# A change to a kernel

A Trainium2 kernel in Tile for eight cores. Each change is traced through the code before it is run; then its result is given, and at the end why.

## The inputs

From the reference program:

~~~python
D_MODEL = 2048
BATCH = 1
SEQ = 256
DEPTH = 1
HEAD_DIM = 64
A_HEADS = 16
A_KV_HEADS = 4
A_WINDOW = 128
A_BLOCK = 128
B_HEADS = 8
B_BLOCK = 256
B_TOPK = 3
B_QCHUNK = 32
C_HEADS = 8
C_LATENT = 128
IDX_HEADS = 8
IDX_DIM = 32
C_TOPK_MAX = 256
C_QCHUNK = 128
REL_BUCKETS = 32
REL_MAX_DIST = 2048
N_ATTN_HEADS = A_HEADS + B_HEADS + C_HEADS
PEER_HEADS = 8
PEER_KEYS = 128
PEER_N = PEER_KEYS * PEER_KEYS
PEER_QDIM = 256
PEER_TOPK = 16
PEER_TCHUNK = 128
EPS = 1e-6
NEG = -1e30
IN_SPLITS = (A_HEADS * HEAD_DIM, A_KV_HEADS * HEAD_DIM, A_KV_HEADS * HEAD_DIM,
             B_HEADS * HEAD_DIM, B_HEADS * HEAD_DIM, B_HEADS * HEAD_DIM,
             C_HEADS * HEAD_DIM, C_LATENT, IDX_HEADS * IDX_DIM, IDX_DIM, IDX_HEADS,
             D_MODEL, D_MODEL, D_MODEL)
IN_COLS = sum(IN_SPLITS)
kernel_name = "hybrid_gated_swa_moba_dsa_peer"
_drawn_inputs = setup_float32
def setup_float32(seed: int = 0) -> dict:
    key = jax.random.key(0)
    ks = jax.random.split(key, 18)
    def nrm(k, shape, scale):
        return jax.random.normal(k, shape, jnp.float32) * scale
    L = DEPTH
    return {
        "x": nrm(ks[0], (BATCH, SEQ, D_MODEL), 1.0),
        "rel_bias": nrm(ks[1], (REL_BUCKETS, N_ATTN_HEADS), 0.5),
        "g_mix": 1.0 + nrm(ks[2], (L, D_MODEL), 0.02),
        "w_in": nrm(ks[3], (L, D_MODEL, IN_COLS), D_MODEL ** -0.5),
        "a_sinks": nrm(ks[4], (L, A_HEADS), 0.5),
        "c_lat_gain": 1.0 + nrm(ks[5], (L, C_LATENT), 0.02),
        "c_w_uk": nrm(ks[6], (L, C_LATENT, C_HEADS, HEAD_DIM), C_LATENT ** -0.5),
        "c_w_uv": nrm(ks[7], (L, C_LATENT, C_HEADS, HEAD_DIM), C_LATENT ** -0.5),
        "w_br_a": nrm(ks[8], (L, A_HEADS * HEAD_DIM, D_MODEL), (A_HEADS * HEAD_DIM) ** -0.5),
        "w_br_b": nrm(ks[9], (L, B_HEADS * HEAD_DIM, D_MODEL), (B_HEADS * HEAD_DIM) ** -0.5),
        "w_br_c": nrm(ks[10], (L, C_HEADS * HEAD_DIM, D_MODEL), (C_HEADS * HEAD_DIM) ** -0.5),
        "w_out": nrm(ks[11], (L, D_MODEL, D_MODEL), D_MODEL ** -0.5),
        "g_ffn": 1.0 + nrm(ks[12], (L, D_MODEL), 0.02),
        "peer_w_q": nrm(ks[13], (L, D_MODEL, PEER_HEADS * PEER_QDIM), D_MODEL ** -0.5),
        "peer_sub_keys": nrm(ks[14], (L, PEER_HEADS, 2, PEER_KEYS, PEER_QDIM // 2), (PEER_QDIM // 2) ** -0.5),
        "peer_u": nrm(ks[15], (L, PEER_N, D_MODEL), D_MODEL ** -0.5),
        "peer_v": nrm(ks[16], (L, PEER_N, D_MODEL), 0.25),
        "g_final": 1.0 + nrm(ks[17], (D_MODEL,), 0.02),
    }
def setup_float32(seed=0):
    import zlib
    import numpy as np
    out = dict(_drawn_inputs(seed))
    spreads = {}
    factors = {'a_sinks': 23.462, 'c_lat_gain': 5.347, 'g_ffn': 10.319, 'g_final': 7.969}
    for name, (base, spread) in spreads.items():
        noise = np.random.default_rng([zlib.crc32(name.encode()), seed]).standard_normal(out[name].shape)
        drawn = base * np.exp(spread * noise) if base else spread * noise
        out[name] = __import__('jax').numpy.asarray(drawn.astype(out[name].dtype))
    for name, factor in factors.items():
        out[name] = (out[name] * factor).astype(out[name].dtype)
    return out
def setup_inputs():
    return {k: jnp.asarray(v).astype(jnp.bfloat16) for k, v in setup_float32(0).items()}
~~~

## The kernel

This version passes the check below. Parts that the changes do not touch are left out, as marked.

~~~python
import math
import numpy as np
import ml_dtypes
from concourse import bass, mybir
BF = mybir.dt.bfloat16
F32 = mybir.dt.float32
U32 = mybir.dt.uint32
ALU = mybir.AluOpType
AF = mybir.ActivationFunctionType
AX = mybir.AxisListType
ALLC = ("core_a", "core_b", "hbm")
GRP = [list(range(8))]
NEG = -1e30
EPS = 1e-6
def input_shard_spec():
    return {
# ... lines 17 to 19 left out
        "w_br_a": (None, None, ALLC),
        "w_br_b": (None, None, ALLC),
        "w_br_c": (None, None, ALLC),
# ... lines 23 to 35 left out
def _const_tables():
    bf = ml_dtypes.bfloat16
    cb = np.zeros((128, 128 * 3 + 512 + 512), np.float32)
    cb[:, 0:128] = np.eye(128)
    cb[:, 128:256] = np.eye(128)[::-1]
    cb[:, 256:384] = 2.0 * np.eye(128)
    for u in range(512):
        d = 255 - u
        if d >= 0:
            cb[_bucket(d), 384 + u] = 1.0
        else:
            cb[32, 384 + u] = NEG
        if d >= 128:
            cb[33, 384 + u] = NEG
    for r in range(4):
        for p in range(32):
            cb[p, 896 + r * 128 + 32 * r + p] = 1.0
# ... lines 53 to 60 left out
    caus = np.where(np.arange(256)[None, :] <= np.arange(256)[:, None], 0.0, NEG).astype(np.float32)
    sel = np.concatenate([eye, caus], axis=1)
    lanes = np.arange(128, dtype=np.float32)[None, :]
    io = np.repeat(np.arange(128), 32)[None, :].astype(bf)
    return cb.astype(bf), cf, eye, caus, lanes, io
def kernel(tc, ins, outs):
# ... lines 67 to 71 left out
    eye_d = nc.inline_tensor(eye_np, name="tab_eye")
    caus_d = nc.inline_tensor(caus_np, name="tab_caus")
# ... lines 74 to 76 left out
    def exchange(items):
        with tc.collective(replica_groups=GRP, shared_outs=[o for o, *_ in items], sems=1) as cc:
            (recv,) = cc.sems
            n = 0
            for o, i, kind, pat in items:
                n += cc.remote_dma_broadcast_einops(o, i, remote_sem=recv, **{kind: pat})
            cc.wait_inc(recv, n, acquire=[o for o, *_ in items])
    P0 = tc.sbuf_pool(name="p0", bufs=1)
    p0 = P0.__enter__()
    psc = tc.psum_pool(name="ps", bufs=1)
    ps = psc.__enter__()
    def ptr(nm="tr"):
        return ps.tile([128, 1024], BF, name=nm, tag="tr", bufs=2)
    def pmm(nm="mm"):
        return ps.tile([128, 512], F32, name=nm, tag="mm", bufs=3)
    def psm(nm="sm"):
        return ps.tile([128, 512], F32, name=nm, tag="sm", bufs=3)
# ... lines 94 to 100 stand in the diff
    gate = [None]
    def ld(dst, src, depth=4):
        i = nc.sync.dma_start(out=dst, in_=src)
        if len(flight) >= depth:
            tc.add_manual_dep(i.ins, flight[-depth].ins.name, DEP, reason="pace")
        if gate[0] is not None:
            tc.add_manual_dep(i.ins, gate[0].ins.name, DEP, reason="gate")
            gate[0] = None
        flight.append(i)
    def after(i):
        gate[0] = i
    x = p1.tile([128, 2, 2048], BF, name="x", tag="x")
    xv = ins["x"].rearrange("b (a p) d -> p (b a) d", p=128)
    cb = p0.tile([128, 1408], BF, name="cb")
    gv = p0.tile([18, 128], BF, name="gv")
    nc.scalar.dma_start(out=cb[:, 0:128], in_=cb_d[:, 0:128])
    ld(x[:, :, 0:1024], xv[:, :, 0:1024])
    nc.scalar.dma_start(out=gv[0:16, :], in_=ins["g_mix"].rearrange("l (k p) -> (l k) p", p=128))
    ld(x[:, :, 1024:2048], xv[:, :, 1024:2048])
    nc.scalar.dma_start(out=gv[16:18, :], in_=ins["g_ffn"].rearrange("l (k p) -> (l k) p", p=128))
    spid = nc.sync.partition_id()
    identb, antib, twoI = cb[:, 0:128], cb[:, 128:256], cb[:, 256:384]
    oh = cb[0:33, 384:896]
    cf = p0.tile([128, 256], F32, name="cf")
    selsum, hmask, iota16, identf = cf[:, 0:32], cf[:, 32:48], cf[:, 48:64], cf[:, 128:256]
    win = ins["w_in"].rearrange("l (k p) c -> p (l k) c", p=128)
    kcol = spid // 2 * 64
    def wcols(dst, width, col):
        ld(dst, win[:, :, bass.ds(col, width)])
    widx = p1.tile([128, 16, 53], BF, name="widx", tag="widx")
    wcols(widx[:], 53, spid * 53 + 3584)
    relo = p0.tile([33, 4], BF, name="relo")
    nc.vector.memset(relo[32:33, :], 1.0)
    rb = ins["rel_bias"]
    ld(relo[0:32, 0:2], rb[:, bass.ds(spid * 2, 2)])
    ld(relo[0:32, 2:3], rb[:, bass.ds(spid + 16, 1)])
    ld(relo[0:32, 3:4], rb[:, bass.ds(spid + 24, 1)])
    ld(cb[0:33, 384:1408], cb_d[0:33, 384:1408])
    ld(cf[:], cf_d[:, :])
    w3 = p1.tile([128, 16, 128], BF, name="wqbqc", tag="wqbqc")
# ... lines 141 to 152 stand in the diff
    wbrbc = p1.tile([128, 8, 256], BF, name="wbrbc")
    wq = p0.tile([128, 16, 256], BF, name="wq")
    UT = [p0.tile([128, 8, 16, 128], BF, name="UT%d" % b, tag="uv%d" % b) for b in range(2)]
    uns = {}
    def uload(i):
        uns[i] = p0.tile([128, 2048], BF, name="un", tag="un", bufs=3)
        ld(uns[i][:], uv[:, i, :])
    def u_steps(i, engs="VA"):
        for hf in range(2):
            pt = ptr("put")
            for k8 in range(8):
                k = hf * 8 + k8
                nc.tensor.transpose(pt[:, k8 * 128:k8 * 128 + 128], uns[i][:, k * 128:k * 128 + 128], identb)
                if k8 % 2:
                    yield
            dst = UT[i // 8][:, i % 8, hf * 8:hf * 8 + 8, :].rearrange("p a b -> p (a b)")
            if engs[hf] == "V":
                nc.vector.tensor_copy(dst, pt[:])
            else:
                nc.scalar.activation(dst, pt[:], AF.Copy)
    def utrans(i, engs="VA"):
        for _ in u_steps(i, engs):
            pass
    def rsqrt_mean(dst, src, n, w):
        tmp = p0.tile([128, w], F32, name="rstmp")
        nc.vector.tensor_scalar(tmp[:], src, 1.0 / n, EPS, op0=ALU.mult, op1=ALU.add)
        nc.gpsimd.tensor_tensor(dst, tmp[:], epsr[:, 0:w], ALU.pow)
    def row_broadcast(src, nm):
        dg = p0.tile([128, 2, 128], F32, name="dg" + nm)
        for a in range(2):
            nc.vector.tensor_scalar(dg[:, a, :], identf, src[:, a:a + 1], None, op0=ALU.mult)
        pb = psm("pb" + nm)
        nc.tensor.matmul(pb[:, 0:256], lhsT=onesf[:], rhs=dg[:].rearrange("p a c -> p (a c)"), start=True, stop=True)
        rbc = p0.tile([128, 256], F32, name="rbc" + nm)
        nc.scalar.activation(rbc[:], pb[:, 0:256], AF.Copy)
        return rbc
    fillq = []
    def fill(n):
        while n > 0 and fillq:
            if next(fillq[0], 0) == 0:
                fillq.pop(0)
            else:
# ... lines 195 to 209 stand in the diff
    pix = [psm("pix%d" % a) for a in range(2)]
    pj3 = pmm("pj3")
    def xt(q):
        pt = ptr("pxt")
        for k4 in range(4):
            for a in range(2):
                nc.tensor.transpose(pt[:, k4 * 256 + a * 128:k4 * 256 + a * 128 + 128], x[:, a, (4 * q + k4) * 128:(4 * q + k4 + 1) * 128], identb)
        for k4 in range(4):
            k = 4 * q + k4
            src = pt[:, k4 * 256:k4 * 256 + 256]
            nc.scalar.activation(xh[:, k, :], src, AF.Copy, scale=gT[:, k:k + 1])
            nc.vector.scalar_tensor_tensor(xl[:, k, :], src, gT[:, k:k + 1], xh[:, k, :], op0=ALU.mult, op1=ALU.subtract)
    def pixq(q):
        for k in range(4 * q, 4 * q + 4):
            for a in range(2):
                for half, src in enumerate((xh, xl)):
                    nc.tensor.matmul(pix[a][:, 0:53], lhsT=src[:, k, a * 128:(a + 1) * 128], rhs=widx[:, k, :],
                                     start=half == 0 and k == 0, stop=half == 1 and k == 15)
    def pj3q(q):
        for k in range(4 * q, 4 * q + 4):
# ... lines 230 to 288 stand in the diff
    wcols(wg[1][:], 256, spid * 256 + 6056)
    skn = p0.tile([128, 2, 128], BF, name="skn")
    ld(skn[:], ins["peer_sub_keys"].rearrange("l h a k d -> k (l h a) d"))
    iotaI = p0.tile([128, 16], F32, name="iotaI")
# ... lines 293 to 316 stand in the diff
    vsbt = p1.tile([128, 2, 128], BF, name="vsbt")
    def proj_steps(w, width, nm, done):
        p = pmm("pj" + nm)
        for k in range(16):
            nc.tensor.matmul(p[0:width, 0:256], lhsT=w[:, k, 0:width], rhs=xh[:, k, :], start=k == 0, stop=k == 15)
            yield 1
        done(p)
    def v_steps():
        p = pmm("pjv")
        for a in range(2):
            for k in range(16):
                nc.tensor.matmul(p[:, a * 128:a * 128 + 128], lhsT=xh[:, k, a * 128:(a + 1) * 128], rhs=w5[:, k, :], start=k == 0, stop=k == 15)
# ... lines 329 to 352 stand in the diff
        nc.tensor.transpose(pk[0:32, a * 128:a * 128 + 128], idxv[:, a, 384:416], identf)
    nc.vector.tensor_copy(ikT[:], pk[0:32, 0:256])
    iqT = p1.tile([32, 8, 32], F32, name="iqT")
    pq = psm("piq")
    for h in range(8):
        for a in range(2):
            nc.tensor.matmul(pq[0:32, h * 32:h * 32 + 32], lhsT=idxv[:, a, 128 + 32 * h:160 + 32 * h], rhs=sel[:, a, :], start=a == 0, stop=a == 1)
    nc.scalar.activation(iqT[:].rearrange("p h q -> p (h q)"), pq[0:32, 0:256], AF.Copy)
    pw = psm("piw")
    for a in range(2):
        nc.tensor.matmul(pw[:, 0:8], lhsT=sel4[:, a, :, :].rearrange("p h q -> p (h q)"), rhs=idxv[:, a, 416:424], start=a == 0, stop=a == 1)
    iwp = p1.tile([128, 2], F32, name="iwp")
    iwj = p1.tile([128, 2, 8], F32, name="iwj")
    for g in range(2):
        nc.vector.tensor_tensor_reduce(out=iwj[:, g, :], in0=pw[:, 0:8], in1=hmask[:, g * 8:g * 8 + 8], scale=1.0, scalar=0.0,
                                       op0=ALU.mult, op1=ALU.add, accum_out=iwp[:, g:g + 1])
    rl = p1.tile([128, 2, 256], F32, name="rl", tag="rl")
    pl = []
    for g in range(2):
# ... lines 372 to 404 stand in the diff
    rz = p1.tile([128, 8], F32, name="rz")
    ske = p1.tile([128, 4], F32, name="ske")
    def scores(hd, qt):
        s = psm("ps%d%d" % (hd, qt))
        n = 128 * (qt + 1)
        sv = s[:, 0:n]
        qs = slice(qt * 128, qt * 128 + 128)
        nc.tensor.matmul(sv, lhsT=antib, rhs=toep[:, hd, 256 - n:256], start=True, stop=False)
        if hd < 2:
            o = hd * 64
            nc.tensor.matmul(sv, lhsT=qa[o:o + 64, qs], rhs=ka[o:o + 64, 0:n], start=False, stop=True)
        elif hd == 2:
            nc.tensor.matmul(sv, lhsT=qb[:, qs], rhs=kb[:, 0:n], start=False, stop=True)
# ... lines 418 to 459 stand in the diff
        if hd < 3:
            vs = slice(64, 128) if hd == 2 else slice(0, 64)
            v0, v1 = vsbt[:, 0, vs], vsbt[:, 1, vs]
            o = 64 if hd == 1 else 0
            dst = py[o:o + 64, 0:256]
            nc.tensor.matmul(dst, lhsT=v0, rhs=pT[:, 0:256], start=True, stop=False)
            nc.tensor.matmul(dst[:, 128:256], lhsT=v1, rhs=pT[:, 256:384], start=False, stop=True)
# ... lines 467 to 530 stand in the diff
    ld(wout[:, 8:16, :], ins["w_out"].rearrange("l (k p) c -> p (l k) c", p=128)[:, 8:16, :])
    for i in range(2):
        uload(i)
    mg = p1.tile([128, 2, 256], BF, name="mg")
    mt = [p1.tile([128, 512], F32, name="mt%d" % ty, tag=("idx", "wqbqc", "wvv")[ty]) for ty in range(3)]
    def branch(ty):
        o = (slice(0, 128), slice(0, 64), slice(64, 128))[ty]
        w, yy = (wbra, yA) if ty == 0 else (wbrbc, yBC)
        p = pmm("pbr%d" % ty)
        for dt in range(2):
            for k in range(8):
                nc.tensor.matmul(p[:, dt * 256:dt * 256 + 256], lhsT=w[o, k, dt * 128:dt * 128 + 128], rhs=yy[o, k, :], start=k == 0, stop=k == 7)
        nc.vector.scalar_tensor_tensor(mt[ty][:], th[ty][:].rearrange("p a t -> p (a t)"), 1.0, p[:], op0=ALU.add, op1=ALU.mult)
    branch(0)
    branch(1)
# ... lines 546 to 554 stand in the diff
    ld(wq[:, 8:16, :], ins["peer_w_q"].rearrange("l (k p) c -> p (l k) c", p=128)[:, 8:16, :])
    uload(2)
    for i in range(2):
        utrans(i, "VA")
    zl = p0.tile([128, 2, 256], BF, name="zl")
    sq = p1.tile([128, 2, 256], F32, name="sq", tag="wqa")
    x2T = p0.tile([128, 2, 256], F32, name="x2T")
    px2 = [pmm("px2%d" % dt) for dt in range(2)]
    for dt in range(2):
        dst = px2[dt][:, 0:256]
        for a in range(2):
            nc.tensor.matmul(dst[:, a * 128:a * 128 + 128], lhsT=xo[:, a, dt * 128:dt * 128 + 128], rhs=twoI, start=a == 0, stop=False)
    for dt in range(2):
        dst = px2[dt][:, 0:256]
        for k in range(16):
            nc.tensor.matmul(dst, lhsT=wout[:, k, dt * 128:dt * 128 + 128], rhs=mga[:, k // 2, k % 2, :], start=False, stop=k == 15)
        nc.vector.tensor_scalar(zl[:, dt, :], dst, zsc[:, dt:dt + 1], None, op0=ALU.mult)
        nc.scalar.activation(sq[:, dt, :], dst, AF.Square, scale=0.5)
        nc.scalar.activation(x2T[:, dt, :], dst, AF.Copy, scale=0.5)
    pss = psm("pss")
# ... lines 575 to 577 left out
    ssl = p0.tile([128, 2], F32, name="ssl")
    zi = nc.vector.tensor_copy(ssl[:], pss[:, 0:2])
    P1.__exit__(None, None, None)
    P2 = tc.sbuf_pool(name="p2", bufs=1, reuse_waits="tile")
    p2 = P2.__enter__()
    za = p2.tile([128, 8, 2, 256], BF, name="za", tag="za")
    ssa = p0.tile([128, 8, 2], F32, name="ssa")
    exchange([(za[:], zl[:], "repeat", "R p a f -> S p R a f"),
              (ssa[:], ssl[:], "repeat", "R p f -> S p R f")])
    after(zi)
# ... lines 588 to 591 left out
    ss2 = p0.tile([128, 2], F32, name="ss2")
    nc.vector.reduce_sum(ss2[:], ssa[:].rearrange("p r a -> p a r"), axis=AX.X)
    r2 = p0.tile([128, 2], F32, name="r2")
    rsqrt_mean(r2[:], ss2[:], 2048, 2)
    MAN1.__exit__(None, None, None)
    SPM = tc.manual_schedule(engines={ET.SP, ET.PE})
    SPM.__enter__()
    pkt = ptr("pkt")
    for hf in range(2):
        nc.tensor.transpose(pkt[:, hf * 128:hf * 128 + 128], skn[:, hf, :], identb)
# ... lines 602 to 604 left out
    for hf in range(2):
        p = pmm("pwq")
        for k in range(16):
            nc.tensor.matmul(p[:, 0:256], lhsT=wq[:, k, hf * 128:hf * 128 + 128], rhs=zk(k), start=k == 0, stop=k == 15)
        nc.scalar.activation(qh[:, 0, hf, :], p[:, 0:256], AF.Copy)
        nc.vector.tensor_tensor(qh[:, 1, hf, :], p[:, 0:256], qh[:, 0, hf, :], ALU.subtract)
    rbc2 = row_broadcast(r2, "2")
    utrans(3)
    S = p2.tile([128, 2, 2, 128], F32, name="S", tag="S")
    slots = p2.tile([128, 2, 3, 16], BF, name="slots")
    for a in range(2):
        p = psm("psk")
        for hf in range(2):
            for hl in range(2):
                nc.tensor.matmul(p[:, hf * 128:hf * 128 + 128], lhsT=qh[:, hl, hf, a * 128:a * 128 + 128], rhs=kT[:, hf, :], start=hl == 0, stop=hl == 1)
        nc.scalar.activation(S[:, a, :, :].rearrange("p h k -> p (h k)"), p[:, 0:256], AF.Copy, scale=r2[:, a:a + 1])
    for a in range(2):
        v16 = p2.tile([128, 2, 16], F32, name="v16", tag="v16", bufs=2)
        i16 = p2.tile([128, 2, 16], U32, name="i16", tag="i16", bufs=2)
        if16 = p2.tile([128, 2, 16], F32, name="if16", tag="if16", bufs=2)
        for hf in range(2):
            wk = p2.tile([128, 128], F32, name="wk", tag="wk", bufs=2)
            nc.vector.max(v16[:, hf, 0:8], S[:, a, hf, :])
            nc.vector.max_index(i16[:, hf, 0:8], v16[:, hf, 0:8], S[:, a, hf, :])
            nc.vector.match_replace(wk[:], v16[:, hf, 0:8], S[:, a, hf, :], -3e38)
            nc.vector.max(v16[:, hf, 8:16], wk[:])
            nc.vector.max_index(i16[:, hf, 8:16], v16[:, hf, 8:16], wk[:])
        nc.vector.tensor_copy(if16[:], i16[:])
        cand = p2.tile([128, 16, 16], F32, name="cand", tag="cand", bufs=2)
        nc.vector.tensor_tensor(cand[:], v16[:, 0, :].unsqueeze(2).to_broadcast([128, 16, 16]), v16[:, 1, :].unsqueeze(1).to_broadcast([128, 16, 16]), ALU.add)
        cw = p2.tile([128, 256], F32, name="cw", tag="cw", bufs=2)
        cfl = cand[:].rearrange("p a b -> p (a b)")
        t16 = p2.tile([128, 16], F32, name="t16", tag="t16", bufs=2)
        pos = p2.tile([128, 16], U32, name="pos", tag="pos", bufs=2)
        nc.vector.max(t16[:, 0:8], cfl)
        nc.vector.max_index(pos[:, 0:8], t16[:, 0:8], cfl)
        nc.vector.match_replace(cw[:], t16[:, 0:8], cfl, -3e38)
        nc.vector.max(t16[:, 8:16], cw[:])
        nc.vector.max_index(pos[:, 8:16], t16[:, 8:16], cw[:])
        nm = p2.tile([128, 1], F32, name="nm", tag="nm", bufs=2)
        nc.vector.tensor_scalar(nm[:], t16[:, 0:1], -1.0, None, op0=ALU.mult)
        ge = p2.tile([128, 16], F32, name="ge", tag="ge", bufs=2)
        gz = p2.tile([128, 1], F32, name="gz", tag="gz", bufs=2)
        nc.scalar.activation(ge[:], t16[:], AF.Exp, bias=nm[:], accum_out=gz[:])
        nc.vector.reciprocal(gz[:], gz[:])
        nc.vector.tensor_scalar(slots[:, a, 2, :], ge[:], gz[:], None, op0=ALU.mult)
        pab = p2.tile([128, 2, 16], U32, name="pab", tag="pab", bufs=2)
        nc.vector.tensor_scalar(pab[:, 0, :], pos[:], 4, None, op0=ALU.logical_shift_right)
        nc.vector.tensor_scalar(pab[:, 1, :], pos[:], 15, None, op0=ALU.bitwise_and)
        pabf = p2.tile([128, 2, 16], F32, name="pabf", tag="pabf", bufs=2)
        nc.vector.tensor_copy(pabf[:], pab[:])
        for hf in range(2):
            eq = p2.tile([128, 16, 16], F32, name="eq", tag="eq", bufs=2)
            nc.vector.tensor_tensor(eq[:], pabf[:, hf, :].unsqueeze(2).to_broadcast([128, 16, 16]), iota16.unsqueeze(1).to_broadcast([128, 16, 16]), ALU.is_equal)
            nc.vector.tensor_tensor(eq[:], eq[:], if16[:, hf, :].unsqueeze(1).to_broadcast([128, 16, 16]), ALU.mult)
            with nc.allow_low_precision("small integers are exact in bf16"):
                nc.vector.reduce_sum(slots[:, a, hf, :], eq[:], axis=AX.X)
    io = p2.tile([128, 128, 32], BF, name="io", tag="io")
    ld(io[:].rearrange("p a b -> p (a b)"), io_d[0:1, :].to_broadcast([128, 4096]))
# ... lines 664 to 667 left out
    def a_steps(i):
        p = pmm("pA")
        for k in range(16):
            nc.tensor.matmul(p[:, 0:256], lhsT=UT[i // 8][:, i % 8, k, :], rhs=zk(k), start=k == 0, stop=k == 15)
            yield
        ag = p2.tile([128, 256], F32, name="ag", tag="ag", bufs=3)
        nc.vector.tensor_tensor(ag[:], p[:, 0:256], rbc2[:], ALU.mult)
        nc.scalar.activation(HA[:, i, :], ag[:], AF.Gelu_apprx_tanh)
    def g_steps():
        for c in range(8):
            oj = p2.tile([128, 128, 32], BF, name="oj", tag="oj", bufs=2)
# ... lines 679 to 685 left out
        for _ in range(n):
# ... lines 687 to 714 left out
    for i in range(GS, 16):
# ... lines 716 to 720 left out
        st = a_steps(i)
# ... lines 722 to 776 left out
~~~

## The check

Each version is built for the chip and then run in the instruction-level simulator with its race detector on. The run must end, and the outputs must be finite and agree with the reference within bounds. A version can fail by a data race, a semaphore race, a deadlock, NaN or inf, wrong values, a read of memory that it has not written, or a refusal by the build. The simulator fills memory that was never written with NaN and refuses most reads of bytes that still belong to an earlier tile. Tile gives a tile its slot at its first write; tiles of one tag take their slots in the order in which the code first writes them, while other ready work may be reordered; a deadlock over slots is found when the kernel is built. The race detector takes semaphore waits and drains, with what follows from them, as order. Queue order serves between TensorE's matmuls and transposes, except in the row-tile case below; on another engine it does not order a compute instruction's write after an earlier compute instruction's read, whatever the distance. It also counts as data races, when nothing orders them, two engines on one PSUM bank and 32-partition quadrant, reads included; two matmuls from different row tiles of one tiling mode into one bank and quadrant; and two Pool instructions in which different Q7 cores both read or both write the same 16 partitions, the cores being counted from each operand's start partition. A wait on an engine's compute instruction covers its earlier compute instructions. Most reads of SBUF or PSUM bytes last written under another tensor's name are refused, padding included.

## Change 1, to the kernel above

~~~diff
--- before.py
+++ after.py
@@ -94,7 +94,7 @@
     P1 = tc.sbuf_pool(name="p1", bufs=1)
     p1 = P1.__enter__()
     ET = mybir.EngineType
-    MAN1 = tc.manual_schedule(engines={ET.PE, ET.DVE, ET.Activation, ET.SP, ET.Pool})
+    MAN1 = tc.manual_schedule(engines={ET.PE, ET.DVE, ET.Activation, ET.SP})
     MAN1.__enter__()
     DEP = mybir.DependencyInfo(mybir.DependencyClass.Sync, mybir.DependencyReason.DATA)
     flight = []
@@ -141,12 +141,22 @@
     wcols(w3[:, :, 0:64], 64, spid * 64 + 1536)
     wcols(w3[:, :, 64:128], 64, spid * 64 + 3072)
     ld(cb[:, 128:384], cb_d[:, 128:384])
+    w1 = p1.tile([128, 16, 128], BF, name="wqa", tag="wqa")
+    wcols(w1[:], 128, spid * 128)
+    w2 = p1.tile([128, 16, 128], BF, name="wka", tag="wka")
+    wcols(w2[:, :, 0:64], 64, kcol + 1024)
+    sel = p0.tile([128, 2, 32], F32, name="sel")
+    ld(sel[:], eye_d[:, :].rearrange("(a p) c -> p a c", p=128)[:, :, bass.ds(spid * 32, 32)])
+    cmask = p0.tile([32, 256], F32, name="cmask")
+    ld(cmask[:], caus_d[bass.ds(spid * 32, 32), :])
     uv = ins["peer_u"].rearrange("l (i j) d -> j (l i) d", j=128)
     vv = ins["peer_v"].rearrange("l (i j) d -> j (l i) d", j=128)
     epsr = p0.tile([128, 2], F32, name="nhalf")
     nc.vector.memset(epsr[:], -0.5)
     onesf = p0.tile([128, 128], F32, name="onesf")
     nc.vector.memset(onesf[:], 1.0)
+    zero = p1.tile([128, 512], BF, name="zero", tag="th2")
+    nc.vector.memset(zero[:], 0.0)
     wg = [p1.tile([128, 16, 256], BF, name="wg%d" % ty, tag="wg", bufs=2) for ty in range(2)]
     xo = p1.tile([128, 2, 256], BF, name="xo")
     wbra = p1.tile([128, 8, 256], BF, name="wbra")
@@ -195,15 +205,21 @@
                 n -= 1
     def fill_all():
         fill(10 ** 9)
-    junk = p1.tile([128, 4, 1024], BF, name="junk", tag="wout")
-    junk2 = p1.tile([128, 2048], F32, name="junk2", tag="wg", bufs=2)
-    ssx = p0.tile([128, 4], F32, name="ssx")
-    nc.gpsimd.tensor_tensor(junk2[:, 0:1024], x[:, 1, 0:1024], x[:, 1, 0:1024], ALU.mult)
-    nc.scalar.activation(junk[:, 0, :], x[:, 0, 0:1024], AF.Square, accum_out=ssx[:, 0:1])
+    warm = psm("warm")
+    for _ in range(11):
+        nc.tensor.matmul(warm[:], lhsT=zero[:, 0:128], rhs=zero[:], start=True, stop=True)
+    junk = p1.tile([128, 2, 2, 1024], BF, name="junk", tag="wout")
+    ssx = p0.tile([128, 2, 2], F32, name="ssx")
+    def stats(hf):
+        x0, x1 = x[:, 0, hf * 1024:hf * 1024 + 1024], x[:, 1, hf * 1024:hf * 1024 + 1024]
+        nc.scalar.activation(junk[:, 0, hf, :], x0, AF.Square, accum_out=ssx[:, 0, hf:hf + 1])
+        nc.vector.scalar_tensor_tensor(junk[:, 1, hf, :], x1, 1.0, x1, op0=ALU.mult, op1=ALU.mult, accum_out=ssx[:, 1, hf:hf + 1])
+    stats(0)
     pg = ptr("pgv")
     nc.tensor.transpose(pg[:, 0:18], gv[:], identb[0:18, 0:18])
     gT = p0.tile([128, 18], F32, name="gT")
     nc.vector.tensor_copy(gT[:], pg[:, 0:18])
+    stats(1)
     zsc = p0.tile([128, 2], F32, name="zsc")
     xh = p1.tile([128, 16, 256], BF, name="xh")
     xl = p1.tile([128, 16, 256], BF, name="xl", tag="xl")
@@ -230,59 +246,48 @@
             nc.tensor.matmul(pj3[:, 0:256], lhsT=w3[:, k, :], rhs=xh[:, k, :], start=k == 0, stop=k == 15)
     xt(0)
     xt(1)
-    pixq(0)
-    xt(2)
     pv = psm("pval")
     nc.tensor.matmul(pv[0:4, 0:512], lhsT=relo[0:33, :], rhs=oh, start=True, stop=True)
-    pixq(1)
-    nc.gpsimd.tensor_tensor(junk2[:, 1024:2048], x[:, 1, 1024:2048], x[:, 1, 1024:2048], ALU.mult)
+    xt(2)
+    ss1 = p0.tile([128, 2], F32, name="ss1")
+    nc.vector.tensor_tensor(ss1[:], ssx[:, :, 0], ssx[:, :, 1], ALU.add)
+    r = p0.tile([128, 2], F32, name="r")
+    rsqrt_mean(r[:], ss1[:], 2048, 2)
+    pixq(0)
+    pj3q(0)
     xt(3)
     vsb = p1.tile([4, 512], BF, name="vsb")
+    pixq(1)
+    pj3q(1)
+    pixq(2)
+    pj3q(2)
+    pixq(3)
+    ixs = p1.tile([128, 2, 53], F32, name="ixs")
+    for a in range(2):
+        li = nc.vector.tensor_scalar(ixs[:, a, :], pix[a][:, 0:53], r[:, a:a + 1], None, op0=ALU.mult)
+    idx = p1.tile([128, 2, 8, 53], F32, name="idx", tag="idx")
     nc.vector.tensor_copy(vsb[:], pv[0:4, 0:512])
     nc.vector.memset(vsb[0:2, 0:128], NEG)
-    nc.scalar.activation(junk[:, 1, :], x[:, 0, 1024:2048], AF.Square, accum_out=ssx[:, 1:2])
-    nc.vector.reduce_sum(ssx[:, 2:3], junk2[:], axis=AX.X)
-    pixq(2)
-    pj3q(0)
-    pj3q(1)
-    pixq(3)
-    ss1 = p0.tile([128, 2], F32, name="ss1")
-    nc.vector.tensor_tensor(ss1[:, 0:1], ssx[:, 0:1], ssx[:, 1:2], ALU.add)
-    nc.vector.tensor_copy(ss1[:, 1:2], ssx[:, 2:3])
-    r = p0.tile([128, 2], F32, name="r")
-    rsqrt_mean(r[:], ss1[:], 2048, 2)
-    ixs = p1.tile([128, 2, 53], F32, name="ixs")
-    for a in range(2):
-        li = nc.vector.tensor_scalar(ixs[:, a, :], pix[a][:, 0:53], r[:, a:a + 1], None, op0=ALU.mult)
-    idx = p1.tile([128, 2, 8, 53], F32, name="idx", tag="idx")
     exchange([(idx[:], ixs[:], "repeat", "R p a f -> S p a R f")])
     idxv = idx[:].rearrange("p a r f -> p a (r f)")
     va = val_d[:, :]
     toep = p1.tile([128, 4, 256], BF, name="toep", tag="widx")
     ld(val_d[:, :], vsb[:])
-    w1 = p1.tile([128, 16, 128], BF, name="wqa", tag="wqa")
-    wcols(w1[:], 128, spid * 128)
-    sel = p0.tile([128, 2, 32], F32, name="sel")
-    ld(sel[:], eye_d[:, :].rearrange("(a p) c -> p a c", p=128)[:, :, bass.ds(spid * 32, 32)])
-    w2 = p1.tile([128, 16, 128], BF, name="wka", tag="wka")
-    wcols(w2[:, :, 0:64], 64, kcol + 1024)
-    cmask = p0.tile([32, 256], F32, name="cmask")
-    ld(cmask[:], caus_d[bass.ds(spid * 32, 32), :])
+    after(li)
+    w4 = p1.tile([128, 16, 64], BF, name="wkb", tag="wkb")
+    wcols(w4[:], 64, spid * 64 + 2048)
+    w5 = p1.tile([128, 16, 128], BF, name="wvv", tag="wvv")
+    wcols(w5[:, :, 0:64], 64, kcol + 1280)
     ld(toep[:], bass.AP(tensor=va.tensor, offset=va.offset, ap=[[1, 128], [512, 4], [1, 256]]))
+    wcols(w5[:, :, 64:128], 64, spid * 64 + 2560)
     cgain = p0.tile([128, 128], BF, name="cgain")
     ld(cgain[:], ins["c_lat_gain"][:, :].to_broadcast([128, 128]))
     wuk2 = p0.tile([128, 2, 64], BF, name="wuk2")
     ukv = ins["c_w_uk"].rearrange("l c h d -> c (l h) d")
     ld(wuk2[:, 0:1, :], ukv)
     ld(wuk2[:, 1:2, :], ukv)
-    after(li)
-    w4 = p1.tile([128, 16, 64], BF, name="wkb", tag="wkb")
-    wcols(w4[:], 64, spid * 64 + 2048)
     snk = p0.tile([128, 2], BF, name="snk")
     ld(snk[:], ins["a_sinks"][:, :].to_broadcast([128, 2]))
-    w5 = p1.tile([128, 16, 128], BF, name="wvv", tag="wvv")
-    wcols(w5[:, :, 0:64], 64, kcol + 1280)
-    wcols(w5[:, :, 64:128], 64, spid * 64 + 2560)
     wuv = p0.tile([128, 1, 64], BF, name="wuv")
     ld(wuv[:], ins["c_w_uv"].rearrange("l c h d -> c (l h) d"))
     wcols(wg[0][:], 256, spid * 256 + 4008)
@@ -293,24 +298,27 @@
     ld(iotaI[:], lanes_d[0:1, bass.ds(spid * 16, 16)].to_broadcast([128, 16]))
     gfin = p0.tile([128, 256], BF, name="gfin")
     ld(gfin[:], ins["g_final"][:].unsqueeze(0).to_broadcast([128, 256]))
-    pj3q(2)
     pj3q(3)
     rbc = row_broadcast(r, "1")
     nc.vector.tensor_scalar(zsc[:], gT[:, 16:18], 0.5, None, op0=ALU.mult)
     sel4 = p1.tile([128, 2, 4, 32], F32, name="sel4")
     nc.vector.tensor_copy(sel4[:], sel[:].unsqueeze(2).to_broadcast([128, 2, 4, 32]))
-    for k in range(16):
-        nc.tensor.matmul(pj3[64:128, 256:512], lhsT=w3[:, k, 64:128], rhs=xl[:, k, :], start=k == 0, stop=k == 15)
+    def scaled(dst, src, sc, n0, n1, nm):
+        t = p1.tile([128, 256], F32, name="st" + nm, tag="gt", bufs=3)
+        nc.scalar.activation(t[n0:n1, :], src, AF.Copy, scale=sc)
+        nc.gpsimd.tensor_tensor(dst, t[n0:n1, :], rbc[n0:n1, :], ALU.mult)
     qb = p1.tile([64, 256], BF, name="qb")
-    nc.vector.scalar_tensor_tensor(qb[:], pj3[0:64, 0:256], 0.125, rbc[0:64, :], op0=ALU.mult, op1=ALU.mult)
     qcf = p1.tile([128, 256], F32, name="qcf")
     qch = p1.tile([128, 2, 256], BF, name="qch")
-    qcl = p1.tile([128, 256], F32, name="qcl", tag="gt", bufs=2)
-    nc.vector.scalar_tensor_tensor(qcf[64:128, :], pj3[64:128, 0:256], 0.125, rbc[64:128, :], op0=ALU.mult, op1=ALU.mult)
-    nc.vector.scalar_tensor_tensor(qcl[64:128, :], pj3[64:128, 256:512], 0.125, rbc[64:128, :], op0=ALU.mult, op1=ALU.mult)
-    nc.vector.tensor_tensor(qcf[64:128, :], qcf[64:128, :], qcl[64:128, :], ALU.add)
-    nc.vector.tensor_copy(qch[64:128, 0, :], qcf[64:128, :])
-    nc.vector.tensor_tensor(qch[64:128, 1, :], qcf[64:128, :], qch[64:128, 0, :], ALU.subtract)
+    def pj3_steps():
+        for k in range(16):
+            nc.tensor.matmul(pj3[64:128, 256:512], lhsT=w3[:, k, 64:128], rhs=xl[:, k, :], start=k == 0, stop=k == 15)
+            yield 1
+        nc.scalar.activation(qcf[64:128, :], pj3[64:128, 256:512], AF.Copy)
+        nc.vector.tensor_tensor(qcf[64:128, :], pj3[64:128, 0:256], qcf[64:128, :], ALU.add)
+        nc.vector.scalar_tensor_tensor(qcf[64:128, :], qcf[64:128, :], 0.125, rbc[64:128, :], op0=ALU.mult, op1=ALU.mult)
+        nc.gpsimd.tensor_copy(qch[64:128, 0, :], qcf[64:128, :])
+        nc.gpsimd.tensor_tensor(qch[64:128, 1, :], qcf[64:128, :], qch[64:128, 0, :], ALU.subtract)
     qa = p1.tile([128, 256], BF, name="qa")
     ka = p1.tile([128, 256], BF, name="ka")
     kb = p1.tile([64, 256], BF, name="kb")
@@ -329,24 +337,36 @@
                 if k % 2:
                     yield 1
             nc.scalar.activation(vsbt[:, a, :], p[:, a * 128:a * 128 + 128], AF.Copy, scale=r[:, a:a + 1])
-    th = [p1.tile([128, 2, 256], F32, name="th%d" % ty, tag=("wkb", "rl", "th2")[ty]) for ty in range(3)]
+    th = {}
+    late = []
+    def flush_tanh():
+        while late:
+            ty, dt, gt = late.pop(0)
+            nc.scalar.activation(th[ty][:, dt, :], gt[:], AF.Tanh)
     def gate_steps(ty):
+        th[ty] = p1.tile([128, 2, 256], F32, name="th%d" % ty, tag=("wkb", "rl", "th2")[ty])
         for dt in range(2):
             p = pmm("pgt")
             for k in range(16):
                 nc.tensor.matmul(p[:, 0:256], lhsT=wg[ty][:, k, dt * 128:dt * 128 + 128], rhs=xh[:, k, :], start=k == 0, stop=k == 15)
                 yield 1
-            gt = p1.tile([128, 256], F32, name="gt", tag="gt", bufs=2)
-            nc.vector.tensor_tensor(gt[:], p[:, 0:256], rbc[:], ALU.mult)
-            nc.scalar.activation(th[ty][:, dt, :], gt[:], AF.Tanh, scale=0.5)
+            gt = p1.tile([128, 256], F32, name="gt", tag="gt", bufs=3)
+            nc.scalar.activation(gt[:], p[:, 0:256], AF.Copy, scale=0.5)
+            nc.gpsimd.tensor_tensor(gt[:], gt[:], rbc[:], ALU.mult)
+            if late:
+                flush_tanh()
+            late.append((ty, dt, gt))
     nc.gpsimd.tensor_copy(w2[:, :, 64:128], w2[:, :, 0:64])
-    fillq.append(proj_steps(w1, 128, "1", lambda p: nc.vector.scalar_tensor_tensor(qa[:], p[:, 0:256], 0.125, rbc[:], op0=ALU.mult, op1=ALU.mult)))
-    fillq.append(proj_steps(w2, 128, "2", lambda p: nc.vector.tensor_tensor(ka[:], p[:, 0:256], rbc[:], ALU.mult)))
-    fillq.append(proj_steps(w4, 64, "4", lambda p: nc.vector.tensor_tensor(kb[:], p[0:64, 0:256], rbc[0:64, :], ALU.mult)))
+    for _ in proj_steps(w1, 128, "1", lambda p: scaled(qa[:], p[:, 0:256], 0.125, 0, 128, "1")):
+        pass
+    scaled(qb[:], pj3[0:64, 0:256], 0.125, 0, 64, "3")
+    fillq.append(proj_steps(w2, 128, "2", lambda p: scaled(ka[:], p[:, 0:256], 1.0, 0, 128, "2")))
+    fillq.append(proj_steps(w4, 64, "4", lambda p: scaled(kb[:], p[0:64, 0:256], 1.0, 0, 64, "4")))
     fillq.append(v_steps())
+    fillq.append(pj3_steps())
     fillq.append(gate_steps(0))
     fillq.append(gate_steps(1))
-    fill(16)
+    fill(12)
     ikT = p1.tile([32, 256], F32, name="ikT")
     pk = psm("pik")
     for a in range(2):
@@ -372,33 +392,13 @@
         pl.append(psm("plg"))
         nc.tensor.matmul(pl[g][:, 0:256], lhsT=iqT[:, 4 * g:4 * g + 4, :].rearrange("p h q -> p (h q)"), rhs=ikT[:], start=True, stop=True)
         nc.vector.tensor_scalar(rl[:, g, :], pl[g][:, 0:256], 0.0, iwp[:, g:g + 1], op0=ALU.max, op1=ALU.mult)
-    ssc = p1.tile([128, 2], F32, name="ssc")
-    cj = p1.tile([128, 128], F32, name="cj")
-    fill(4)
+    fill(6)
     psc2 = psm("psc")
     for g in range(2):
         nc.tensor.matmul(psc2[0:32, 0:256], lhsT=selsum, rhs=rl[:, g, :], start=g == 0, stop=g == 1)
     sc = p1.tile([32, 256], F32, name="sc")
     nc.vector.tensor_tensor(sc[:], psc2[0:32, 0:256], cmask[:], ALU.add)
     m8 = p1.tile([32, 8], F32, name="m8")
-    for rnd in range(8):
-        nc.vector.max(m8[:], sc[:])
-        nc.vector.match_replace(sc[:], m8[:], sc[:], -3e38)
-        fill(6)
-    mk = p1.tile([32, 256], BF, name="mk")
-    mi = nc.vector.tensor_scalar(mk[:], sc[:], -2e38, NEG, op0=ALU.is_gt, op1=ALU.mult)
-    mka = p1.tile([32, 8, 256], BF, name="mka", tag="wqa")
-    exchange([(mka[:], mk[:], "repeat", "R p f -> S p R f")])
-    after(mi)
-    ld(wbra[:], ins["w_br_a"].rearrange("l (k p) c -> p (l k) c", p=128))
-    ld(wbrbc[0:64, :, :], ins["w_br_b"].rearrange("l (k p) c -> p (l k) c", p=64))
-    ld(wbrbc[64:128, :, :], ins["w_br_c"].rearrange("l (k p) c -> p (l k) c", p=64))
-    ld(xo[:], xv[:, :, bass.ds(spid * 256, 256)])
-    for a in range(2):
-        nc.vector.tensor_tensor_reduce(out=cj[:], in0=idxv[:, a, 0:128], in1=idxv[:, a, 0:128], scale=1.0, scalar=0.0,
-                                       op0=ALU.mult, op1=ALU.add, accum_out=ssc[:, a:a + 1])
-    rc = p1.tile([128, 2], F32, name="rc")
-    rsqrt_mean(rc[:], ssc[:], 128, 2)
     mx = p1.tile([128, 8], F32, name="mx")
     ngm = p1.tile([128, 8], F32, name="ngm")
     zz = p1.tile([128, 8], F32, name="zz")
@@ -418,42 +418,46 @@
         else:
             for x1, x2_ in ((0, 0), (0, 1), (1, 0)):
                 nc.tensor.matmul(sv, lhsT=qab[:, x1, qs], rhs=cnT[:, x2_, 0:n], start=False, stop=False)
-            for rr in range(4):
-                nc.tensor.matmul(sv, lhsT=cb[0:32, 896 + rr * 128:1024 + rr * 128], rhs=mka[:, qt * 4 + rr, 0:n], start=False, stop=rr == 3)
         return sv
-    def softmax(hd, qt, sv):
-        n = 128 * (qt + 1)
+    def smax(hd, qt):
         c = hd * 2 + qt
-        nc.vector.reduce_max(mx[:, c:c + 1], sv, axis=AX.X)
+        nc.vector.reduce_max(mx[:, c:c + 1], sv[hd, qt], axis=AX.X)
         if hd < 2:
             nc.vector.tensor_scalar(ngm[:, c:c + 1], mx[:, c:c + 1], snk[:, hd:hd + 1], -1.0, op0=ALU.max, op1=ALU.mult)
         else:
             nc.vector.tensor_scalar(ngm[:, c:c + 1], mx[:, c:c + 1], -1.0, None, op0=ALU.mult)
-        pr = p1.tile([128, 256], BF, name="pr%d%d" % (hd, qt), tag="pr", bufs=4)
-        nc.scalar.activation(pr[:, 0:n], sv, AF.Exp, bias=ngm[:, c:c + 1], accum_out=zz[:, c:c + 1])
-        if hd < 2:
-            nc.scalar.activation(ske[:, c:c + 1], snk[:, hd:hd + 1], AF.Exp, bias=ngm[:, c:c + 1])
-        return pr
-    def normalize(hd, prs):
+    def sexp(hd):
+        for qt in range(2):
+            n = 128 * (qt + 1)
+            c = hd * 2 + qt
+            pr[hd, qt] = p1.tile([128, 256], BF, name="pr%d%d" % (hd, qt), tag="pr", bufs=4)
+            nc.scalar.activation(pr[hd, qt][:, 0:n], sv[hd, qt], AF.Exp, bias=ngm[:, c:c + 1], accum_out=zz[:, c:c + 1])
+            if hd < 2:
+                nc.scalar.activation(ske[:, c:c + 1], snk[:, hd:hd + 1], AF.Exp, bias=ngm[:, c:c + 1])
+    def norm(hd, eng=None):
         c = hd * 2
         if hd < 2:
             nc.vector.tensor_tensor(zz[:, c:c + 2], zz[:, c:c + 2], ske[:, c:c + 2], ALU.add)
         nc.vector.reciprocal(rz[:, c:c + 2], zz[:, c:c + 2])
         for qt in range(2):
             n = 128 * (qt + 1)
-            nc.vector.tensor_scalar(prs[qt][:, 0:n], prs[qt][:, 0:n], rz[:, c + qt:c + qt + 1], None, op0=ALU.mult)
+            (eng or nc.gpsimd).tensor_scalar(pr[hd, qt][:, 0:n], pr[hd, qt][:, 0:n], rz[:, c + qt:c + qt + 1], None, op0=ALU.mult)
     ya_l = p1.tile([128, 256], BF, name="ya_l")
     yb_l = p1.tile([64, 256], BF, name="yb_l")
     yc_l = p1.tile([128, 256], BF, name="yc_l")
     yA = p1.tile([128, 8, 256], BF, name="yA", tag="x")
     yBC = p1.tile([128, 8, 256], BF, name="yBC", tag="wka")
-    def ptrans(hd, prs):
+    def ptrans(hd, fast=False):
+        prs = (pr[hd, 0], pr[hd, 1])
         pp = ptr("ppt%d" % hd)
         nc.tensor.transpose(pp[:, 0:128], prs[0][:, 0:128], identb)
         nc.tensor.transpose(pp[:, 128:256], prs[1][:, 0:128], identb)
         nc.tensor.transpose(pp[:, 256:384], prs[1][:, 128:256], identb)
         pT = p1.tile([128, 384], BF, name="pT%d" % hd, tag="pT", bufs=2)
-        nc.vector.tensor_copy(pT[:], pp[:, 0:384])
+        if fast:
+            nc.vector.tensor_copy(pT[:], pp[:, 0:384])
+        else:
+            nc.scalar.activation(pT[:], pp[:, 0:384], AF.Copy)
         return pT
     def values(hd, pT):
         py = psm("py%d" % hd)
@@ -467,64 +471,126 @@
             return nc.scalar.activation(yb_l[:] if hd == 2 else ya_l[o:o + 64, :], dst, AF.Copy)
         nc.tensor.matmul(py[:, 0:256], lhsT=cnh[:, 0, 0, :], rhs=pT[:, 0:256], start=True, stop=False)
         nc.tensor.matmul(py[:, 128:256], lhsT=cnh[:, 0, 1, :], rhs=pT[:, 256:384], start=False, stop=True)
-        oc = p1.tile([128, 256], BF, name="oc")
+        oc = p1.tile([128, 256], BF, name="oc", tag="pr", bufs=4)
         nc.scalar.activation(oc[:], py[:, 0:256], AF.Copy)
         py2 = psm("py2")
         nc.tensor.matmul(py2[64:128, 0:256], lhsT=wuv[:, 0, :], rhs=oc[:], start=True, stop=True)
         return nc.scalar.activation(yc_l[64:128, :], py2[64:128, 0:256], AF.Copy)
-    sA = [scores(0, 0), scores(0, 1)]
-    pA0 = [softmax(0, q, sA[q]) for q in range(2)]
+    ssc = p1.tile([128, 2], F32, name="ssc")
+    cj = p1.tile([128, 128], F32, name="cj")
+    rc = p1.tile([128, 2], F32, name="rc")
     cn = p1.tile([128, 2, 128], F32, name="cn")
     cnh = p1.tile([128, 2, 2, 128], BF, name="cnh")
+    cnT = p1.tile([128, 2, 256], BF, name="cnT")
+    wukT = p1.tile([128, 128], BF, name="wukT")
+    qab = p1.tile([128, 2, 256], BF, name="qab")
+    def top(n):
+        for _ in range(n):
+            nc.vector.max(m8[:], sc[:])
+            yield 1
+            nc.vector.match_replace(sc[:], m8[:], sc[:], -3e38)
+            yield 1
+    tg = top(8)
+    def t64(n=1):
+        for _ in range(n):
+            next(tg, 0)
+    pr = {}
+    sv = {}
+    def mxop(hd, qt):
+        nc.vector.reduce_max(mx[:, hd * 2 + qt:hd * 2 + qt + 1], sv[hd, qt], axis=AX.X)
+    t64(2)
+    fill(20)
+    for a in range(2):
+        nc.vector.tensor_tensor_reduce(out=cj[:], in0=idxv[:, a, 0:128], in1=idxv[:, a, 0:128], scale=1.0, scalar=0.0,
+                                       op0=ALU.mult, op1=ALU.add, accum_out=ssc[:, a:a + 1])
+        t64()
+    rsqrt_mean(rc[:], ssc[:], 128, 2)
+    t64()
+    for qt in range(2):
+        sv[0, qt] = scores(0, qt)
+    fill(6)
     for a in range(2):
         nc.vector.scalar_tensor_tensor(cn[:, a, :], idxv[:, a, 0:128], rc[:, a:a + 1], cgain[:], op0=ALU.mult, op1=ALU.mult)
-        nc.scalar.activation(cnh[:, 0, a, :], cn[:, a, :], AF.Copy)
+        nc.gpsimd.tensor_copy(cnh[:, 0, a, :], cn[:, a, :])
         nc.gpsimd.tensor_tensor(cnh[:, 1, a, :], cn[:, a, :], cnh[:, 0, a, :], ALU.subtract)
-    fill(6)
-    sB = [scores(1, 0), scores(1, 1)]
-    normalize(0, pA0)
-    pA1 = [softmax(1, q, sB[q]) for q in range(2)]
-    tA0 = ptrans(0, pA0)
+        t64()
+    for qt in range(2):
+        smax(0, qt)
+        t64()
+    fill(8)
+    sv[1, 0] = scores(1, 0)
+    sexp(0)
+    t64()
+    smax(1, 0)
+    t64()
+    fill(8)
+    sv[1, 1] = scores(1, 1)
     pct = ptr("pct")
     for a in range(2):
         for hl in range(2):
             nc.tensor.transpose(pct[:, hl * 256 + a * 128:hl * 256 + a * 128 + 128], cnh[:, hl, a, :], identb)
     nc.tensor.transpose(pct[:, 512:640], wuk2[:].rearrange("p a d -> p (a d)"), identb)
-    cnT = p1.tile([128, 2, 256], BF, name="cnT")
+    norm(0)
+    t64()
+    smax(1, 1)
+    t64()
+    fill(8)
     nc.scalar.activation(cnT[:].rearrange("p a t -> p (a t)"), pct[:, 0:512], AF.Copy)
-    wukT = p1.tile([128, 128], BF, name="wukT")
-    nc.vector.tensor_copy(wukT[:], pct[:, 512:640])
+    nc.scalar.activation(wukT[:], pct[:, 512:640], AF.Copy)
+    sexp(1)
+    t64()
+    tA0 = ptrans(0)
+    fill(6)
+    sv[2, 0] = scores(2, 0)
+    t64()
+    norm(1)
+    sv[2, 1] = scores(2, 1)
+    smax(2, 0)
     values(0, tA0)
+    t64(20)
+    mk = p1.tile([32, 256], BF, name="mk")
+    mi = nc.vector.tensor_scalar(mk[:], sc[:], -2e38, NEG, op0=ALU.is_gt, op1=ALU.mult)
+    mka = p1.tile([32, 8, 256], BF, name="mka", tag="wout")
+    exchange([(mka[:], mk[:], "repeat", "R p f -> S p R f")])
+    after(mi)
+    ld(wbra[:], ins["w_br_a"].rearrange("l (k p) c -> p (l k) c", p=128))
+    ld(wbrbc[0:64, :, :], ins["w_br_b"].rearrange("l (k p) c -> p (l k) c", p=64))
+    wg.append(p1.tile([128, 16, 256], BF, name="wg2", tag="wg", bufs=2))
+    wcols(wg[2][:], 256, spid * 256 + (4008 + 2048 * 2))
+    ld(wbrbc[64:128, :, :], ins["w_br_c"].rearrange("l (k p) c -> p (l k) c", p=64))
+    ld(xo[:], xv[:, :, bass.ds(spid * 256, 256)])
+    smax(2, 1)
+    sexp(2)
+    fill(4)
     pqa = psm("pqab")
     for hl in range(2):
         nc.tensor.matmul(pqa[:, 0:256], lhsT=wukT[64:128, :], rhs=qch[64:128, hl, :], start=hl == 0, stop=hl == 1)
-    qab = p1.tile([128, 2, 256], BF, name="qab")
     nc.scalar.activation(qab[:, 0, :], pqa[:, 0:256], AF.Copy)
     nc.vector.tensor_tensor(qab[:, 1, :], pqa[:, 0:256], qab[:, 0, :], ALU.subtract)
-    normalize(1, pA1)
-    tA1 = ptrans(1, pA1)
+    tA1 = ptrans(1)
     fill(4)
-    sB = [scores(2, 0), scores(2, 1)]
-    pB = [softmax(2, q, sB[q]) for q in range(2)]
+    norm(2)
     values(1, tA1)
-    sC = [scores(3, 0)]
-    pC = [softmax(3, 0, sC[0])]
-    sC.append(scores(3, 1))
-    normalize(2, pB)
-    pC.append(softmax(3, 1, sC[1]))
-    tB = ptrans(2, pB)
-    fill(4)
+    for qt in range(2):
+        sv[3, qt] = scores(3, qt)
+    tB = ptrans(2)
+    fill(6)
     values(2, tB)
     exchange([(yA[:], ya_l[:], "repeat", "R p f -> S p R f"),
               (yBC[0:64, :, :], yb_l[:], "repeat", "R p f -> S p R f")])
-    normalize(3, pC)
-    tC = ptrans(3, pC)
-    fill(4)
+    for qt in range(2):
+        for rr in range(4):
+            nc.tensor.matmul(sv[3, qt], lhsT=cb[0:32, 896 + rr * 128:1024 + rr * 128], rhs=mka[:, qt * 4 + rr, 0:128 * (qt + 1)], start=False, stop=rr == 3)
+        smax(3, qt)
+    sexp(3)
+    norm(3, nc.vector)
+    fill(12)
+    tC = ptrans(3, True)
+    fill(6)
     ci = values(3, tC)
     exchange([(yBC[64:128, :, :], yc_l[64:128, :], "repeat", "R p f -> S p R f")])
     fill_all()
-    wg.append(p1.tile([128, 16, 256], BF, name="wg2", tag="wg", bufs=2))
-    wcols(wg[2][:], 256, spid * 256 + (4008 + 2048 * 2))
+    flush_tanh()
     wout = p1.tile([128, 16, 256], BF, name="wout", tag="wout")
     after(ci)
     ld(wout[:, 0:8, :], ins["w_out"].rearrange("l (k p) c -> p (l k) c", p=128)[:, 0:8, :])
@@ -546,9 +612,15 @@
     nc.vector.tensor_tensor(mt[0][:], mt[0][:], mt[1][:], ALU.add)
     fillq.append(gate_steps(2))
     fill_all()
+    flush_tanh()
     mga = p1.tile([128, 8, 2, 256], BF, name="mga", tag="xl")
-    branch(2)
-    mgi = nc.vector.tensor_tensor(mg[:].rearrange("p a t -> p (a t)"), mt[0][:], mt[2][:], ALU.add)
+    p = pmm("pbr2")
+    for dt in range(2):
+        d = slice(dt * 256, dt * 256 + 256)
+        for k in range(8):
+            nc.tensor.matmul(p[:, d], lhsT=wbrbc[64:128, k, dt * 128:dt * 128 + 128], rhs=yBC[64:128, k, :], start=k == 0, stop=k == 7)
+        nc.vector.scalar_tensor_tensor(mt[2][:, d], th[2][:, dt, :], 1.0, p[:, d], op0=ALU.add, op1=ALU.mult)
+        mgi = nc.vector.tensor_tensor(mg[:, dt, :], mt[0][:, d], mt[2][:, d], ALU.add)
     exchange([(mga[:], mg[:], "repeat", "R p a f -> S p R a f")])
     after(mgi)
     ld(wq[:, 0:8, :], ins["peer_w_q"].rearrange("l (k p) c -> p (l k) c", p=128)[:, 0:8, :])
~~~

### Trace

1. The hunks, in order.
 - Pool leaves `manual_schedule`.
 - `w1`, `w2`, `sel`, `cmask` loads move earlier. New `zero` takes tag "th2".
 - Eleven `warm` matmuls go into tag "sm". `stats` replaces the Pool squares; `junk` keeps tag "wout".
 - `pv`, `pixq`, `pj3q`, `ixs` and the loads after the first exchange are reordered.
 - `scaled` uses ACT and Pool with tag "gt", now three buffers. `pj3_steps` enters the fill queue and writes `qch[64:128]` on Pool.
 - `late`/`flush_tanh` delay the Tanh. `th` becomes a dictionary.
 - Top-64 is spread by `t64`. The attention order changes, the `tensor_scalar` of `norm` runs on Pool for heads 0 to 2, `mka` takes tag "wout", and `oc` takes tag "pr".
 - `wg2` loads before the last reads of `wg0`. Branch 2 is split by `dt`.

2. PSUM tag "sm", start. First writes are `warm`, `pv`, `pix0`, `pix1`. With three slots, `pix1` takes the bank of `warm`, whose matmuls precede it in PE order. `zero` is fully memset before the matmuls. Its 1024 bytes fit the 2048-byte slot that `th2` takes much later. This closes.

3. Statistics. `x0` and `x1` cover 1024 columns each. `ssx[:, a, hf]` receives four values, and `ss1` adds `ssx[:, :, 0]` to `ssx[:, :, 1]`, so both halves count for both rows. The accumulator output is F32. The operands are all in SBUF. The values equal the old ones up to rounding.

4. Does the `toep` load lose its order after `ld(val_d[:, :], vsb[:])`? The pace edge goes four transfers back. Previously the fourth earlier one was `w1`, not the store, so tracking of `val_d` carried the order. The store and the read still name the same tensor, in the same order, so that dependency stands.

5. Fill counts. The queue holds 16 (`w2`), 16 (`w4`), 16 (`v`), 16 (`pj3_steps`), 32, 32. Cumulative fills are 12, 18, 38, 44, 52, 60, 68, 74, 78, 82, 88, 100, 106, all. `ka` ends on the 17th resume, before `scores(0, 0)` at 38. `kb` ends on the 33rd, before `scores(2, 0)` at 74. `vsbt` ends by 52 and `qch` by 68, ahead of `values(0)` and `pqab`. No reader precedes its writer.

6. Tag "gt". At most one delayed Gelu-side tile and one new one are alive, because `flush_tanh` runs before `late.append`. Three slots suffice. The first `th[0]` write is at the resume after 96; `w4` was last read at 32. `th[1]` follows the `rl` reads by `psc2`. The final `flush_tanh` precedes `branch(0)`. The word for the delayed tiles in this step should be Tanh inputs, not Gelu. The scale 0.5 moved into the ACT copy, so Tanh sees the same argument.

7. Tag "sm" in attention. `ps00`, `ps01`, `ps10` fill three banks. `sexp(0)` precedes `ps11`. `sexp(1)` precedes `ps20`, and `py0` takes the bank of `ps11`. `ps30` and `ps31` stay open during `values(2)`, which takes the third bank. `py3` reuses that. No cycle appears. The open groups sit alone in their banks, so no other `start` clears their bits.

8. Top-64. Eight rounds give 16 yields; `t64(20)` exhausts the rest before `mk`. The mask matmuls add onto open groups before `smax(3, qt)`. Values hold.

9. `wg2`. Could its load hang? It waits for `wg0`, read through resume 96 in `fill(12)`. Before that PE needs `mka`, whose exchange precedes the load. The branch weights behind the load on SP are read only after `fill_all`. No loop closes, even with later exchanges behind it. `mka` (4096 bytes) follows `junk` and precedes `wout` in its slot. `pr00` to `oc` rotate over four slots with each `ptrans` earlier than the reuse.

10. Space. The third "gt" buffer adds 1024 bytes and `oc` gives back 512, a net 512. The full total needs omitted declarations, so it cannot be formed.

11. PSUM and Pool. The Pool reads include those of `t`, `gt`, `pr`, `cn`, `qcf`: all SBUF, so these operands are legal. `pj3[64:128, 256:512]` starts a new group after the first half is complete; bits clear, data stays. The DVE add waits for the ACT copy through `qcf`. Branch 2 reads half a bank while PE may write the other, and Tile serializes two engines on one bank.

12. Pool core assignment. `nc.gpsimd.tensor_copy(qch[64:128, 0, :], qcf[64:128, :])` starts at partition 64. Counted from that start, cores 0 to 3 read and write partitions 64 to 127. `norm(0)` issues `tensor_scalar(pr[hd, qt]...)` over 128 partitions, where cores 4 to 7 serve 64 to 127. Is there a wait between them? `norm(0)` is at fill 60, the `qch` copy at 65 to 68. The copy waits for the DVE product, which waits for `pj3` and an ACT copy. The first PE reader of the normalized `pr` is `ptrans(0)`, after the `pj3` matmuls. The DVE work between (`t64`, `smax(1, 1)`) reads `sc`, PSUM and small statistics, not `pr`. The chain into `qch` therefore never passes `norm(0)`.

13. Does Pool order itself? The Trainium skill (GPSIMD Engine Reference) says consecutive Pool instructions are no barrier: each core begins its share of the next one alone. When nothing orders them, the check counts different cores both reading or both writing the same 16 partitions as a race. The bytes differ (`pr` against `qch`), so no byte dependency gives a semaphore. Dropping Pool from the manual schedule adds no order either. Whether the builder adds an order for this pattern is not shown.

14. Weighing. Slots, values, fill counts and the exchanges close. The open place is the pair of Pool accesses starting at partition 64 beside those starting at 0, with no printed wait. The forecast is a data race on Pool, with the reservation of step 13.

Verdict before the run: it fails with a data race (chance of passing: 44 in 100).

### Result

The version passed the check.

## Why change 1 passed

A near version read memory that it had not written, or went out of bounds:

~~~text
concourse.bass_interp.WorkerFailure: Worker process crashed during simulation: 1 (exit code 1), 2 (exit code 1), 3 (exit code 1), 4 (exit code 1), 5 (exit code 1), 6 (exit code 1), 7 (exit code 1), 8 (exit code 1)
Worker 1 raised RuntimeError: Attempt to read data for sbuf tensor th1_390 (id: 61) accessed memory that's potentially conflicting with
- rl_460 (line 388, id: 69)
(The other workers' errors are in this exception's `raised`, and on stderr.)
~~~

From that version to this one:

~~~diff
--- before.py
+++ after.py
@@ -338,5 +338,5 @@
                     yield 1
             nc.scalar.activation(vsbt[:, a, :], p[:, a * 128:a * 128 + 128], AF.Copy, scale=r[:, a:a + 1])
-    th = [p1.tile([128, 2, 256], F32, name="th%d" % ty, tag=("wkb", "rl", "th2")[ty]) for ty in range(3)]
+    th = {}
     late = []
     def flush_tanh():
@@ -345,4 +345,5 @@
             nc.scalar.activation(th[ty][:, dt, :], gt[:], AF.Tanh)
     def gate_steps(ty):
+        th[ty] = p1.tile([128, 2, 256], F32, name="th%d" % ty, tag=("wkb", "rl", "th2")[ty])
         for dt in range(2):
             p = pmm("pgt")
@@ -590,4 +591,5 @@
     exchange([(yBC[64:128, :, :], yc_l[64:128, :], "repeat", "R p f -> S p R f")])
     fill_all()
+    flush_tanh()
     wout = p1.tile([128, 16, 256], BF, name="wout", tag="wout")
     after(ci)
~~~

The easiest place to break is the delayed Tanh. `gate_steps` only queues its newest tile with `late.append((ty, dt, gt))`, and an older entry is written when a later one arrives. Gate 1's first half flushes `(0, 1)`, and its second half flushes `(1, 0)`. The entry `(1, 1)` is still in `late` when `fill_all()` has emptied the queue.

`branch(1)` then reads `th[ty][:]`, both halves. The line that keeps this right is the `flush_tanh()` after `fill_all()`, which emits the Tanh of `(1, 1)` before `branch(0)` and `branch(1)`.

The near version lacks that line. `th1` shares tag "rl" with `rl`, so its unwritten second half, 256 F32 or 1024 bytes per partition, still held `rl`. The message names exactly that pair: a read of `th1_390` conflicting with `rl_460`. The deciding rule comes from the check's text and the message: most reads of bytes that still belong to an earlier tile are refused.

The move of `p1.tile` into `gate_steps` likely decides nothing, because a slot is given at the first write; that edit alone was not run. For gate 2, `flush_tanh()` stands after the second `fill_all()`, so `(2, 1)` is written before `mt[2]` reads it.

On a chip. No chip run of this version is shown, and a pass in the simulator leaves that open.

The trace in hindsight. Step 13 led to the wrong forecast. It granted that "The bytes differ (`pr` against `qch`)" and still counted a race. The check's text speaks only of "the same 16 partitions", and step 13 read that as partition numbers, whatever the bytes. `norm(0)` touches `pr` and `rz`; the two Pool instructions on `qch[64:128]` touch `qcf` and `qch`. They share no bytes, and the run reported no race for them. The pass does not show that common bytes are needed: as step 13 granted, whether the builder adds an order for this pattern is not shown. The hazard the skill page describes is one core reading what another core wrote in the preceding instruction, which needs common bytes. An operand that many of the printed Pool operations do share, `rbc`, is read by Pool from partition 0 each time, so by the same cores. Step 14 rests on the same pair. What step 12 says of the cores and of the wait chain stands.

Step 6 did state that "The final `flush_tanh` precedes `branch(0)`", but only while counting "gt" slots. It never asked which entry remains after the last resume, `(1, 1)`, or what its bytes hold otherwise. Its "Gelu" slip was corrected there. The fill counts of step 5 recount correctly.

To carry over. When a write is deferred into a list that only the next producer empties, check which entry is left after the last producer and that a flush precedes its first reader. For a Pool pair in which different cores both read or both write the same 16 partitions, check first what orders the two.
